# A change to a kernel

A Trainium2 kernel in raw Bass. Each change is traced through the code before it is run; then its result is given, and at the end why.

## The inputs

From the reference program:

~~~python
D_MODEL = 1024
BATCH = 1
SEQ = 256
DEPTH = 1
N_HEADS = 8
HEAD_DIM = 64
ATTN_WIDTH = N_HEADS * HEAD_DIM
ATTN_SCALE = HEAD_DIM ** -0.5
IDX_HEADS = 8
IDX_DIM = 64
IDX_SCALE = (IDX_HEADS ** -0.5) * (IDX_DIM ** -0.5)
TOPK_MAX = 256
Q_BLOCK = 128
CONV_CH = 512
CONV_WIDTH = 31
N_BRANCH = 2
N_BUCKETS = 32
MAX_DISTANCE = 128
N_EXPERTS = 32
TOP_K_EXPERTS = 4
D_EXPERT = 1024
SWIGLU_LIMIT = 7.0
SWIGLU_ALPHA = 1.702
PLE_DIM = 256
LN_EPS = 1e-5
DEEPNORM_ALPHA = (2 * DEPTH) ** 0.25
DEEPNORM_BETA = (8 * DEPTH) ** -0.25
IN_SPLITS = [ATTN_WIDTH, ATTN_WIDTH, ATTN_WIDTH, IDX_HEADS * IDX_DIM, IDX_DIM, IDX_HEADS,
             2 * CONV_CH, D_MODEL, D_MODEL]
IN_COLS = sum(IN_SPLITS)
kernel_name = "hybrid_dsa_conformer_moe_block"
_drawn_inputs = setup_inputs
def setup_inputs(seed: int = 0) -> dict:
    key = jax.random.key(seed)
    ks = jax.random.split(key, 26)
    f32 = jnp.float32
    def nrm(k, shape, fan_in, scale=1.0):
        return jax.random.normal(k, shape, f32) * (scale * fan_in ** -0.5)
    def small(k, shape, s=0.02):
        return jax.random.normal(k, shape, f32) * s
    L = DEPTH
    return {
        "x": jax.random.normal(ks[0], (BATCH, SEQ, D_MODEL), f32),
        "p": jax.random.normal(ks[1], (DEPTH, BATCH, SEQ, PLE_DIM), f32),
        "w_in": nrm(ks[2], (L, D_MODEL, IN_COLS), D_MODEL),
        "b_in": small(ks[3], (L, IN_COLS)),
        "w_o_attn": nrm(ks[4], (L, ATTN_WIDTH, D_MODEL), ATTN_WIDTH),
        "w_dw": nrm(ks[5], (L, CONV_WIDTH, CONV_CH), CONV_WIDTH),
        "b_dw": small(ks[6], (L, CONV_CH)),
        "conv_ln_g": 1.0 + small(ks[7], (L, CONV_CH)),
        "conv_ln_b": small(ks[8], (L, CONV_CH)),
        "w_o_conv": nrm(ks[9], (L, CONV_CH, D_MODEL), CONV_CH),
        "w_out": nrm(ks[10], (L, D_MODEL, D_MODEL), D_MODEL, DEEPNORM_BETA),
        "ln1_g": 1.0 + small(ks[11], (L, D_MODEL)),
        "ln1_b": small(ks[12], (L, D_MODEL)),
        "w_router": nrm(ks[13], (L, D_MODEL, N_EXPERTS), D_MODEL),
        "b_router": small(ks[14], (L, N_EXPERTS), 0.01),
        "w_gate_up": nrm(ks[15], (L, N_EXPERTS, D_MODEL, 2 * D_EXPERT), D_MODEL),
        "b_gate_up": small(ks[16], (L, N_EXPERTS, 2 * D_EXPERT)),
        "w_down": nrm(ks[17], (L, N_EXPERTS, D_EXPERT, D_MODEL), D_EXPERT, DEEPNORM_BETA),
        "b_down": small(ks[18], (L, N_EXPERTS, D_MODEL)),
        "w_ple_gate": nrm(ks[19], (L, D_MODEL, D_MODEL), D_MODEL),
        "w_ple_proj": nrm(ks[20], (L, PLE_DIM, D_MODEL), PLE_DIM, DEEPNORM_BETA),
        "ln2_g": 1.0 + small(ks[21], (L, D_MODEL)),
        "ln2_b": small(ks[22], (L, D_MODEL)),
        "rel_bias": small(ks[23], (N_BUCKETS, N_HEADS), 0.5),
    }
def setup_inputs(seed=0):
    import zlib
    import numpy as np
    out = dict(_drawn_inputs(seed))
    spreads = {}
    factors = {'b_dw': 3.281,
     'conv_ln_g': 4.217,
     'conv_ln_b': 4.547,
     'b_router': 3.382,
     'b_gate_up': 8.0,
     'b_down': 6.627,
     'ln2_g': 2.748,
     'ln2_b': 2.828}
    for name, (base, spread) in spreads.items():
        noise = np.random.default_rng([zlib.crc32(name.encode()), seed]).standard_normal(out[name].shape)
        drawn = base * np.exp(spread * noise) if base else spread * noise
        out[name] = __import__('jax').numpy.asarray(drawn.astype(out[name].dtype))
    for name, factor in factors.items():
        out[name] = (out[name] * factor).astype(out[name].dtype)
    return out
~~~

## The kernel

This version passes the check below. Parts that the changes do not touch are left out, as marked.

~~~python
import concourse.bass as bass
from concourse import mybir
from contextlib import ExitStack
import math
import numpy as np
D, S, P = 1024, 256, 128
NT = S // P
KD = D // P
H, HD = 8, 64
TOPK = min(256, S // 4)
IDX_SCALE = (8 ** -0.5) * (64 ** -0.5)
CW, CC = 31, 512
TAPS = 6
assert (CW - 1) % TAPS == 0
NB = 32
NE, TOPE = 32, 4
PD = 256
CAP = 64
WIDE = 2 * CAP
# ... lines 20 to 22 left out
NEG = -1.0e30
BELOW = -3.0e38
TAKEN = -3.4e38
NOT_THERE = 3.4e38
NMORE = (S - WIDE) // CAP
# ... lines 28 to 33 stand in the diff
ES = 11
SLOT = 2048
PAIR = 2 * SLOT
VK = 256 + 72
FRONT = ([("in", QI0, 256), ("in", QI0 + 256, 256), ("in", V0, VK), ("in", KI0, 0)]
# ... lines 39 to 53 left out
def further_passes():
    return np.stack([np.repeat(WIDE + CAP * np.arange(NMORE), NE), np.tile(np.arange(NE), NMORE)], axis=1).astype(np.float32)
# ... lines 56 to 58 left out
    def up(self, k=1):
        self.n += k
        return self.n
def program(nc, x, xT, pT, w_in, consts1, consts2, b_in, w_oa, w_oc, w_out,
            w_gu, w_dn, b_dn, w_pg, w_pp, ln2g, ln2b, relb, out, table):
    F32, I32 = mybir.dt.float32, mybir.dt.int32
    ALU, ACT, AX = mybir.AluOpType, mybir.ActivationFunctionType, mybir.AxisListType
    ctx = ExitStack()
    with ctx:
        def sb(name, shape, dt=F32):
# ... lines 69 to 75 stand in the diff
            return arena[:, at:at + n]
        x1 = view(0, 2048).rearrange("p (t d) -> p t d", t=NT)
        x_sb = x1
        SC = 2048
# ... lines 80 to 92 left out
        spare_row = view(SC + 2048, SLOT)
        XT = view(SC, 1024).rearrange("p (k q c) -> p k q c", k=KD, q=2)
        ysb = view(SC + 1024, 512)
        h_gate, h_up, sg = (view(SC + 2048 + 512 * j, 512) for j in range(3))
        gt, up, act = h_gate, h_up, h_gate
# ... lines 98 to 106 left out
        ring = view(RING, NS * SLOT).rearrange("p (n s) -> p n s", n=NS)
        EX = RING + NS * SLOT
# ... lines 109 to 131 left out
        ident, upper, ones = view(o, P), view(o + 2 * P, P), view(o + 3 * P, P)
# ... lines 133 to 143 left out
        ln1_col = view(o, 2 * KD)
# ... lines 145 to 155 left out
        assert o + 88 >= EX + 5 * PAIR + 512 + NE + 51 + 784 + S
        mv = view(o + 88, 4).rearrange("p (t h) -> p t h", t=NT)
        rstd = view(o + 92, 2)
        epsc = view(o + 94, 1)
        o += 95
        NEP = NE + 2
        mask = view(o, NT * NEP).rearrange("p (t e) -> p t e", t=NT)
        gate = view(o + 68, NT * NEP).rearrange("p (t e) -> p t e", t=NT)
        slot1 = view(o + 136, NT * NEP).rearrange("p (t e) -> p t e", t=NT)
        rl = view(o + 204, NT * NE).rearrange("p (t e) -> p t e", t=NT)
        o += 268
        selg = view(o, 512).rearrange("p (q t h c) -> p q t h c", q=2, t=NT, h=2)
        need = view(o + 512, 1)[0:MORE, :]
        place = view(o + 513, LIST)[0:MORE, :]
# ... lines 170 to 176 stand in the diff
        picked = sb("picked", [P, NT, NE])
        more = sb("more", [1, LIST + 1], I32)
        wide = sb("wide", [1, NE], I32)
        total = [[bank[2 * t + n] for n in range(2)] for t in range(NT)]
# ... lines 181 to 184 left out
        arrived = [sem(f"slot{i}_arrived") for i in range(NS)]
# ... lines 186 to 194 left out
        v_chain = sem("v_chain")
# ... lines 196 to 218 left out
        rl_done, rl_shift, rl_exp = sem("rl_done"), sem("rl_shift"), sem("rl_exp")
        mask_ready, cum_done, more_ready = sem("mask_ready"), sem("cum_done"), sem("more_ready")
        rank_done, list_done = sem("rank_done"), sem("list_done")
        wide_ready = sem("wide_ready")
# ... lines 223 to 228 stand in the diff
        g2_out = sem("g2_out")
        gu_done = sem("gu_done")
        h_out = sem("h_out")
        t_done, t_read = sem("t_done"), sem("t_read")
# ... lines 233 to 243 left out
        def wslot(i):
            return ring[:, (i + 1) % NS, :]
        def front_slot(i, size):
            return view(RING + (i + 1) % NS * SLOT, size)
# ... lines 248 to 256 left out
        def wait_chunk(eng, i):
            eng.wait_ge(arrived[i % NS], 16 * (i // NS + (i % NS not in (0, 1, 3))))
# ... lines 259 to 278 left out
        slots, slot_no, last_in = list(range(ES)), [], []
        for n in range(NMP + CPE):
            i = slots.pop(0)
            last_in.append(max([m for m in range(n) if slot_no[m] == i], default=-1))
            slot_no.append(i)
            if n != PP:
                slots.append(i)
        def place_of(n):
            return ((NF - NS + 1) // 2 % (NS // 2) + slot_no[n]) % ES
# ... lines 288 to 294 left out
        for n in range(NMP + CPE):
            if n == SPARE:
                arrival.append(None)
            elif n - 1 in JOINED:
# ... lines 299 to 308 left out
        def load_pair(sp, n, e, c, piece=None):
            if n == SPARE:
                for to, at in ((spare_row, slice(SLOT, PAIR)), (slot_of(n)[:, 0:SLOT], slice(0, SLOT))):
# ... lines 312 to 320 left out
            if n == NG - 1:
                for half, done in enumerate((e_in[slot_no[n]], last_down_in)):
                    at = slice(half * SLOT, (half + 1) * SLOT)
# ... lines 324 to 358 left out
            return bank[4 * t + j][:, 0:256]
        def gather(pe, b=4, ks=range(KD)):
            for k in ks:
                for t in range(NT):
                    mm = pe.matmul(bank[b + k // 4][:, (k % 4) * P:(k % 4 + 1) * P], x1[:, t, k * P:(k + 1) * P],
# ... lines 364 to 377 stand in the diff
            for t in range(NT):
                mm = pe.transpose(to[:, t * P:(t + 1) * P], of[:, t].rearrange("p h c -> p (h c)"), ident)
            return mm
        def product(pe, to, rows, w, first, last):
            for half in range(2):
                mm = pe.matmul(to[half * CAP:(half + 1) * CAP, :], rows, w[:, half * 512:(half + 1) * 512],
                               start=first, stop=last)
            return mm
        def turn(pe, rows, to, js=range(4)):
            for j in js:
                mm = pe.transpose(to[:, j * P:(j + 1) * P], rows[:, j * P:(j + 1) * P], ident)
            return mm
        def down_rows(a, i, r):
            at = r * P + i * CAP
            return a[:, at:at + CAP]
        def combine(pe, q, first=False, last=False, done=None, rows=ysb, ts=range(NT)):
            for t in ts:
                for n in range(2):
                    a = n * CAP
                    mm = pe.matmul(total[t][n][:, :], G2[q][a:a + CAP, t * P:(t + 1) * P], rows[a:a + CAP, :],
# ... lines 398 to 401 left out
        def bias_of(e, g, f, n):
            at = g * 8 + f
            return bgu[:, bass.ds(e, 1), at:at + n].rearrange("p e f -> p (e f)").unsqueeze(2).to_broadcast([P, n, CAP])
        def by_bias(a, n):
            return a.rearrange("p (f c) -> p f c", f=n)
        def swiglu(v, e, b, of_gate, of_up, gt, up, to, two, n=None):
# ... lines 408 to 412 left out
            nc.vector.tensor_tensor(by_bias(gt, 8), by_bias(of_gate[:, :], 8), bias_of(e, 0, 0, 8), ALU.add).then_inc(sw_step, 1)
# ... lines 414 to 416 left out
            for j in range(2):
                at = slice(256 * j, 256 * j + 256)
                i = nc.vector.tensor_tensor(by_bias(up[:, at], 4), by_bias(of_up[:, at], 4), bias_of(e, 1, 4 * j, 4), ALU.add)
# ... lines 420 to 422 left out
                elif two:
# ... lines 424 to 432 left out
                nc.vector.scalar_tensor_tensor(up[:, at], up[:, at], 1.0, gt[:, at], ALU.add, ALU.mult
# ... lines 434 to 436 left out
                nc.vector.tensor_tensor(to[:, at], up[:, at], sg[:, at], ALU.mult).then_inc(act_ready, 1 + 2 * skip * j)
        def last_swiglu(v, e):
            r = e * 2
            v.wait_ge(t_done, e * 7 + 2)
            nc.vector.tensor_tensor(by_bias(gt, 8), by_bias(gate_turned[:, :], 8), bias_of(e, 0, 0, 8), ALU.add).then_inc(sw_step, 1)
# ... lines 442 to 445 left out
            nc.vector.tensor_tensor(sg, sg, gt, ALU.mult).then_inc(sw_step, 11)
            v.wait_ge(sw_step, r * 6 + 12)
            v.wait_ge(t_done, e * 7 + 3)
            for j in range(4):
                at = slice(P * j, P * j + P)
                i = nc.vector.scalar_tensor_tensor(by_bias(up[:, at], 2), by_bias(up_turned[:, at], 2), 1.0,
                                                   bias_of(e, 1, 2 * j, 2), ALU.add, ALU.add)
# ... lines 453 to 455 left out
                elif j == 3:
# ... lines 457 to 463 left out
                nc.vector.tensor_tensor(act[:, at], up[:, at], sg[:, at], ALU.mult).then_inc(act_ready, 1)
# ... lines 465 to 468 left out
        def one_hot(v, first):
            nc.vector.tensor_tensor(sel[:, :, :, :],
                                    iota_c[:, 0:CAP].unsqueeze(1).unsqueeze(1).to_broadcast([P, NT, 2, CAP]),
                                    slot1[:, :, bass.ds(first, 2)].unsqueeze(3).to_broadcast([P, NT, 2, CAP]),
                                    ALU.is_equal).then_inc(sel_ready, 1)
        def first_one_hot(v, t, done):
            nc.vector.tensor_tensor(sel[:, t, :, :], iota_c[:, 0:CAP].unsqueeze(1).to_broadcast([P, 2, CAP]),
                                    slot1[:, t, 0:2].unsqueeze(2).to_broadcast([P, 2, CAP]),
                                    ALU.is_equal).then_inc(done, 1)
        def gates_by_slot(v, first, n0):
            v.wait_ge(sel_ready, n0)
            for q in range(2):
                for t in range(NT):
                    nc.vector.tensor_tensor(
                        selg[:, q, t, :, :], sel[:, t, q:q + 1, :].to_broadcast([P, 2, CAP]),
                        gate[:, t, bass.ds(first + q, 1)].unsqueeze(2).to_broadcast([P, 2, CAP]),
                        ALU.mult).then_inc(selg_ready if (q, t) == (1, 1) else selg_part, 1)
# ... lines 486 to 488 left out
        def select_second(v, e, q):
            v.wait_ge(sgt_done, e + 1)
            nc.vector.tensor_tensor(sel_b, iota_c[:, CAP:WIDE].unsqueeze(1).to_broadcast([P, NT, CAP]),
                                    slot1[:, :, bass.ds(e, 1)].to_broadcast([P, NT, CAP]),
                                    ALU.is_equal).then_inc(selb_ready, 1)
            v.wait_ge(selb_ready, 3 * e + 1)
            nc.vector.tensor_scalar(slot1[:, :, bass.ds(e, 1)], slot1[:, :, bass.ds(e, 1)], float(CAP),
                                    None, ALU.subtract).then_inc(selb_ready, 1)
            for t in range(NT):
                nc.vector.tensor_tensor(
                    selg[:, q, t, :, :], sel_b[:, t, :].unsqueeze(1).to_broadcast([P, 2, CAP]),
                    gate[:, t, bass.ds(e, 1)].unsqueeze(2).to_broadcast([P, 2, CAP]),
                    ALU.mult).then_inc(selg_part if t == 0 else selb_ready, 1)
        def xt_part(a, k, of):
            return a.activation(XT[:, k, :, :].rearrange("p q c -> p (q c)"), of[:, (k % 4) * P:(k % 4 + 1) * P], ACT.Identity,
                                bias=ln1_col[:, KD + k:KD + k + 1], scale=ln1_col[:, k:k + 1])
        def xt_out(a, n, b0=4, whole=(True, True)):
            for b in range(2):
                a.wait_ge(gath_done, (n - 2) * 2 + (b + 4))
                if not whole[b]:
                    for k in range(4 * b, 4 * b + 4):
                        i = xt_part(a, k, bank[b0 + b])
                    i.then_inc(xt_half if b == 0 else xt_ready, 1)
                    continue
                a.activation(XT[:, 4 * b:4 * b + 4, :, :], bank[b0 + b][:, :].rearrange("p (k q c) -> p k q c", k=4, q=2),
                             ACT.Identity).then_inc(xt_half if b == 0 else xt_ready, 1)
# ... lines 515 to 518 left out
        with nc.Block() as block:
            @block.sync
            def _(sp):
# ... lines 522 to 532 left out
                for i in range(2, NF):
# ... lines 534 to 536 left out
                    if i >= NS:
                        sp.wait_ge(*front_used(i - NS))
# ... lines 539 to 542 left out
                    if flat is w_in:
                        sp.dma_start(front_slot(i, size).rearrange("p (q m) -> p q m", q=4),
                                     runs.rearrange("(q p m) -> p q m", q=4, p=P)).then_inc(arrived[i % NS], 16)
                    else:
                        sp.dma_start(wslot(i)[:, 0:size], runs.rearrange("(p m) -> p m", p=P)
                                     ).then_inc(arrived[i % NS], 16)
# ... lines 549 to 566 left out
                for n in range(2):
                    sp.dma_start(ysb[n * CAP:n * CAP + NE, :], b_dn[:, n * 512:(n + 1) * 512]).then_inc(bias_rows, 16)
# ... lines 569 to 607 left out
            def _(g):
                n = Tally()
                g.memset(ident, 0.0).then_inc(consts, 1)
                g.memset(upper, 1.0).then_inc(consts, 1)
# ... lines 612 to 614 left out
                g.memset(mask[:, :, :], 0.0).then_inc(consts, 1)
                g.memset(gate[:, :, :], 0.0).then_inc(consts, 1)
                g.memset(slot1[:, :, :], 0.0).then_inc(consts, 1)
                g.iota(iota_c, [[1, WIDE]], base=1, channel_multiplier=0,
# ... lines 619 to 622 left out
                g.affine_select(out=ident, in_=ident, compare_op=ALU.not_equal, fill=1.0, base=0,
                                pattern=[[-1, P]], channel_multiplier=1).then_inc(consts, 1)
                g.affine_select(out=upper, in_=upper, compare_op=ALU.is_gt, fill=0.0, base=0,
# ... lines 626 to 638 left out
                for h in range(0, H, 2):
                    g.tensor_tensor(bias[:, h:h + 2, :], bias[:, h:h + 2, :],
                                    amask.unsqueeze(1).to_broadcast([P, 2, 3 * P]), ALU.add).then_inc(bias_masked, 2)
# ... lines 642 to 645 left out
            def _(pe):
# ... lines 647 to 688 left out
                for t in range(NT):
                    mm = pe.transpose(bank[5][:, t * P:(t + 1) * P], ki_rows[:, t, :], ident)
# ... lines 691 to 741 left out
                def turn_probs(h):
                    if h >= 2:
                        pe.wait_ge(pt_out, h - 1)
                    for j, at in enumerate((0, P, 2 * P)):
                        mm = pe.transpose(bank[4 + h % 2][:, j * P:(j + 1) * P], logit[:, h, at:at + P], ident)
# ... lines 747 to 758 left out
                pe.matmul(bank[7][:, 0:2 * NE], ones, route_sum[:, :], start=True, stop=True).then_inc(sums_done, 1)
# ... lines 760 to 800 left out
                def turn_res(t, j):
# ... lines 802 to 804 left out
                    for k in range(2):
                        mm = pe.transpose(turn_bank(t, j)[:, k * P:(k + 1) * P],
                                          res[:, t, (2 * j + k) * P:(2 * j + k + 1) * P], ident)
# ... lines 808 to 830 left out
                pe.matmul(bank[6][:, 0:NE], upper, mask[:, 0, 0:NE], start=True, stop=True).then_inc(cum_done, 1)
# ... lines 832 to 834 left out
                pe.wait_ge(sel_half, 1)
                pe.matmul(bank[6][:, NE:2 * NE], ones, mask[:, 0, 0:NE], start=True, stop=False)
                pe.wait_ge(res_ready, 8)
                first_gather(pe, 0, range(2))
# ... lines 839 to 845 stand in the diff
                    for t in range(NT):
                        mm = pe.matmul(bank[5][j * NE:(j + 1) * NE, 0:1], mask[:, t, 0:NE], ones[:, 0:1],
                                       start=(t == 0), stop=(t == NT - 1))
                mm.then_inc(cum_done, 1)
                pe.wait_ge(sel_ready, 1)
# ... lines 851 to 855 left out
                def rank_further():
                    pe.matmul(bank[6][0:MORE, RANK:RANK + 1], upper[0:MORE, 0:MORE], need, start=True, stop=True
# ... lines 858 to 867 left out
                def row_of(e, k, w):
                    return spare_row if (e, k) == (0, 7) else w[:, k % 2 * SLOT:(k % 2 + 1) * SLOT]
# ... lines 870 to 876 left out
                def use_gate_up(e, q, weights, wait_xt=False, ends=False):
                    def part(k, g, w):
                        return product(pe, (gate_sum, up_sum)[g], XT[:, k, q, :], w[:, g * 1024:(g + 1) * 1024],
                                       k == 0, k == KD - 1)
                    for k in range(KD - 2):
                        if k % 2 == 0:
                            w = weights(k // 2)
                        if wait_xt and k == 1:
                            first_gather(pe, 1, range(2, 4))
# ... lines 886 to 892 stand in the diff
                        of = w[:, k % 2 * SLOT:(k % 2 + 1) * SLOT]
                        part(k, 0, of)
                        mm = part(k, 1, of)
                        if k % 2 == 1:
                            mm.then_inc(chunk_used, 1)
                        elif wait_xt:
# ... lines 899 to 904 left out
                    if wait_xt:
                        pe.wait_ge(xt_ready, 1)
                    for g in range(2):
                        if g and ends:
                            pe.wait_ge(last_up_in[0], 16)
                        mm = part(KD - 2, g, w[:, 0:SLOT])
# ... lines 911 to 915 left out
                        part(KD - 1, g, spare_row if wait_xt else w[:, SLOT:PAIR]).then_inc(gu_done, 1)
# ... lines 917 to 931 left out
                def first_round(e, q, weights, ks):
                    for k in ks:
# ... lines 934 to 936 left out
                        for g, to in enumerate((gate_sum, up_sum)):
                            product(pe, to, XT[:, k, q, :], w[:, g * 1024:(g + 1) * 1024], k == 0, False)
                def by_moved_row(to, rows, w):
                    for half, of in enumerate((spare_row_moved, w[:, 1536:2048])):
                        mm = pe.matmul(to[half * CAP:(half + 1) * CAP, :], rows, of, start=False, stop=True)
                    return mm
                def use_gate_up_twice(e, q, weights, ahead):
                    for k in range(KD):
# ... lines 945 to 955 left out
                        if k >= ahead:
                            for g, to in enumerate((gate_sum, up_sum)):
                                if (e, k, g) == (0, KD - 1, 1):
                                    mm = by_moved_row(to, XT[:, k, q, :], w)
                                else:
                                    mm = product(pe, to, XT[:, k, q, :], w[:, g * 1024:(g + 1) * 1024], k == 0, k == KD - 1)
# ... lines 962 to 967 left out
                def use_down(e, weights, begins=False, ends=False):
                    pe.wait_ge(sig_in, e * 2 + 2)
                    for i in range(2):
                        w = weights(4 + i)
                        for r in range(4):
# ... lines 973 to 976 left out
                            elif i == 0 and r % 2 == 0:
# ... lines 978 to 985 left out
                def use_down_twice(e, weights):
                    if e % 2 == 1 and e < NE - 1:
                        pe.wait_ge(xt_ready, e // 2 + 2)
# ... lines 989 to 1010 left out
                def next_gather(e):
                    pe.wait_ge(sel_ready, e // 2 + 2)
# ... lines 1013 to 1019 left out
                def turn_bias(to):
                    pe.wait_ge(bias_gates, 1)
                    for t in range(NT):
                        mm = pe.transpose(to[:, t * P:(t + 1) * P], gate_rows[:, t, :], ident)
# ... lines 1024 to 1035 left out
                def spread_gains(e):
                    b = WHOLE.index(e)
                    for j, to in enumerate((gate_sum, up_sum)):
                        if j:
                            pe.wait_ge(g2_out, e + 2)
                        for k in range(4):
                            at = j * KD + 4 * b + k
                            mm = pe.matmul(to[:, k * P:(k + 1) * P], ln1_col[:, at:at + 1].to_broadcast([P, P]), ident,
# ... lines 1044 to 1050 left out
                def one_round(e):
# ... lines 1052 to 1070 left out
                    elif 1 < e < NE - 1:
# ... lines 1072 to 1080 left out
                        pe.wait_ge(g2_out, e + 2)
                def two_rounds(e):
                    q = e % 2
                    weights = lambda c: pair(load_no(e, c))
                    if e and q == 0:
# ... lines 1086 to 1091 stand in the diff
                    if e == 0:
                        rank_further()
                        list_further()
                        pe.wait_ge(more_out, 1)
                        turn_bias(gate_turned)
                        pe.wait_ge(xt_ready, 1)
# ... lines 1098 to 1103 left out
                    for k in range(KD):
                        for t in range(NT):
                            mm = pe.matmul(gate_turned[:, k * CAP:(k + 1) * CAP], x1[:, t, k * P:(k + 1) * P],
# ... lines 1107 to 1122 left out
                    for t in range(NT):
                        mm = pe.transpose(gate_sum[:, t * P:(t + 1) * P],
                                          selg[:, q, t].rearrange("p h c -> p (h c)"), ident)
# ... lines 1126 to 1140 left out
                for e in range(NE):
                    if e % 2 == 0:
                        if e:
                            pe.wait_ge(xt_ready, e // 2 + 1)
# ... lines 1145 to 1155 left out
                for t in range(NT):
                    for n in range(2):
                        pe.wait_ge(h_ready, 2 * t + n + 1)
                        for k in range(4 * n, 4 * n + 4):
                            mm = pe.transpose(bank[4 + 2 * t + n][:, (k % 4) * P:(k % 4 + 1) * P],
                                              h_sb[:, t, k * P:(k + 1) * P], ident)
# ... lines 1162 to 1180 left out
                with pe.Fori(0, n_more) as r:
# ... lines 1182 to 1187 left out
                    pe.wait_ge(sel_ready, r + (NE // 2 + 1))
# ... lines 1189 to 1191 left out
                    pe.wait_ge(xt_ready, r + (NE // 2 + 1))
# ... lines 1193 to 1200 left out
                for t in range(NT):
                    for n in range(2):
                        pe.matmul(total[t][n][:, :], ident, gate[:, 0, NE:NE + 1].to_broadcast([P, 512]),
# ... lines 1204 to 1207 left out
            def _(a):
# ... lines 1209 to 1231 left out
                a.dma_start(table.rearrange("(r c) h i -> (c h) r i", c=NC),
                            tab_sb.unsqueeze(1).to_broadcast([P, P // NC, S + P])).then_inc(tab_out, 16)
# ... lines 1234 to 1281 left out
                def root(t):
                    a.wait_ge(var1, t + 1)
                    a.activation(rstd[:, t:t + 1], mv[:, t, 1:2], ACT.Sqrt, bias=epsc).then_inc(std1, 1)
# ... lines 1285 to 1288 left out
                                 ).then_inc(rt_out, 1)
                root(0)
                for t in range(NT):
                    for j in range(4):
                        turned(t, j)
# ... lines 1294 to 1307 stand in the diff
                def gates_out(e, q, of):
                    a.wait_ge(sgt_done, e + 1)
                    a.activation(G2[q], of[:, 0:S], ACT.Identity).then_inc(g2_out, 1)
                def sums_out(e):
                    a.wait_ge(gu_done, e * 2 + 1)
# ... lines 1313 to 1348 left out
                def two_rounds(e):
# ... lines 1350 to 1359 left out
                    for b in range(2):
# ... lines 1361 to 1363 left out
                        else:
                            for k in range(4):
                                at = 4 * b + k
                                i = a.activation(XT_b[:, at, :], of[:, k, :], ACT.Identity,
                                                 bias=ln1_col[:, KD + at:KD + at + 1], scale=ln1_col[:, at:at + 1])
# ... lines 1369 to 1419 left out
                for t in range(NT):
# ... lines 1421 to 1424 left out
                    a.activation(rstd[:, t:t + 1], mv[:, t, 1:2], ACT.Sqrt, bias=epsc).then_inc(std2, 1)
            @block.vector
            def _(v):
# ... lines 1428 to 1432 left out
                nc.vector.tensor_copy(relb_copies.rearrange("b (c h) -> b c h", h=H),
                                      relb_sb[:, :].unsqueeze(1).to_broadcast([NB, NC, H])).then_inc(first_ready, 1)
                v.wait_ge(small_in, 16)
                nc.vector.tensor_scalar(bq, bT_sb[:, 4:8], 0.125, None, ALU.mult).then_inc(first_ready, 1)
                for t in range(NT):
                    v.wait_ge(v_done, t + 1)
                    nc.vector.tensor_copy(ki_rows[:, t, :].rearrange("p (h d) -> p h d", h=2),
                                          bank[6 + t][:, 256:320].unsqueeze(1).to_broadcast([P, 2, 64])).then_inc(ki_rows_out, 1)
                    nc.vector.tensor_tensor(wsc[:, t, :], bank[6 + t][:, 320:VK], bwi, ALU.add).then_inc(v_chain, 1)
                v.wait_ge(v_chain, c.up(2))
                nc.vector.tensor_scalar(wsc, wsc, IDX_SCALE, None, ALU.mult).then_inc(wi_out, 1)
                v.wait_ge(late_in, 32)
                for t in range(NT):
                    nc.vector.tensor_tensor(v_sb[:, t, 0:256], bank[6 + t][:, 0:256], vb[:, 0:256], ALU.add).then_inc(v_out, 1)
                v.wait_ge(wi_out, 1)
                for h in range(H):
                    v.wait_ge(relu_out, h + 1)
                    for t, (lo, n) in enumerate(((0, P), (P, S))):
                        if h == 0:
                            i = nc.vector.tensor_scalar(score[:, lo:lo + n], relu[:, 0, lo:lo + n],
                                                        wsc[:, t, 0:1], None, ALU.mult)
                        else:
                            v.wait_ge(relu_used, 2 * h - 1 + t)
                            i = nc.vector.scalar_tensor_tensor(score[:, lo:lo + n], relu[:, h % 2, lo:lo + n],
                                                               wsc[:, t, h:h + 1], score[:, lo:lo + n],
                                                               ALU.mult, ALU.add)
# ... lines 1459 to 1471 left out
                nc.vector.tensor_scalar(amask[TOPK:P, 0:P], rest[TOPK:P, 0:P], -3.2e38, NEG, ALU.is_gt, ALU.mult
                                        ).then_inc(chosen, 1)
                nc.vector.tensor_scalar(amask[:, P:3 * P], rest[:, P:3 * P], -3.2e38, NEG, ALU.is_gt, ALU.mult
                                        ).then_inc(chosen, 1)
                v.wait_ge(tab_ready, 1)
                nc.vector.tensor_tensor(route_bias, wr_sb[:, :, :],
                                        ln1_col[:, KD:2 * KD].unsqueeze(2).to_broadcast([P, KD, NE]), ALU.mult
                                        ).then_inc(v_chain, 1)
                v.wait_ge(v_chain, c.up())
                nc.vector.tensor_tensor(wr_sb[:, :, :], wr_sb[:, :, :],
                                        ln1_col[:, 0:KD].unsqueeze(2).to_broadcast([P, KD, NE]), ALU.mult
                                        ).then_inc(v_chain, 1)
                v.wait_ge(v_chain, c.up())
                nc.vector.tensor_reduce(route_sum[:, 0:NE], wr_sb[:, :, :].rearrange("p k e -> p e k"), AX.X, ALU.add
                                        ).then_inc(sums_ready, 1)
                nc.vector.tensor_reduce(route_sum[:, NE:2 * NE], route_bias.rearrange("p k e -> p e k"), AX.X, ALU.add
                                        ).then_inc(sums_ready, 1)
                for t in range(NT):
                    v.wait_ge(v_done, t + 3)
                    nc.vector.tensor_tensor(v_sb[:, t, 256:512], bank[6 + t][:, 0:256], vb[:, 256:512], ALU.add).then_inc(v_out, 1)
                for h in range(H):
                    v.wait_ge(bias_masked, h + 1)
                    v.wait_ge(lg_done, h + 1)
                    nc.vector.tensor_tensor(logit[:, h, :], bank[4 + h % 4][:, 0:3 * P], bias[:, h, :], ALU.add
                                            ).then_inc(lg_out, 1)
                v.wait_ge(lg_out, 8)
                for t, (lo, n) in enumerate(((0, P), (P, S))):
                    nc.vector.tensor_reduce(mx[:, t, :], logit[:, :, lo:lo + n], AX.X, ALU.max).then_inc(v_chain, 1)
# ... lines 1500 to 1505 stand in the diff
                    nc.vector.tensor_tensor(u_sb[:, at, CW - 1:U], cy[:, at, :], cg[:, at, :], ALU.mult).then_inc(v_chain, 1)
                    v.wait_ge(v_chain, c.up())
                    for a in (2 * half, 2 * half + 1):
                        nc.vector.tensor_scalar(cy[:, a, :], u_sb[:, a, 0:S], dw[:, a, 0:1], cv[:, 0, a:a + 1],
                                                ALU.mult, ALU.add).then_inc(v_chain, 1)
                    c.up(2)
                    base = c.n
                    with v.Fori(0, (CW - 1) // TAPS) as i:
                        for k in range(TAPS):
                            j = i * TAPS + (k + 1)
                            for a in (2 * half, 2 * half + 1):
                                v.wait_ge(v_chain, i * (2 * TAPS) + (base - 1 + a % 2 + 2 * k))
                                nc.vector.scalar_tensor_tensor(cy[:, a, :], u_sb[:, a, bass.ds(j, S)],
                                                               dw[:, a, bass.ds(j, 1)], cy[:, a, :],
                                                               ALU.mult, ALU.add).then_inc(v_chain, 1)
                    v.wait_ge(v_chain, c.up(2 * (CW - 1)))
                    if half == 0:
# ... lines 1523 to 1525 left out
                        for t, (lo, n) in enumerate(((0, P), (P, S))):
                            nc.vector.tensor_tensor(logit[:, :, lo:lo + n], logit[:, :, lo:lo + n],
                                                    ssum[:, t, :].unsqueeze(2).to_broadcast([P, H, n]), ALU.mult
                                                    ).then_inc(probs_ready, 1)
                def sum_channels(of, done):
                    nc.vector.tensor_tensor(ch_pair, of[:, 0:2, :], of[:, 2:4, :], ALU.add).then_inc(v_chain, 1)
                    v.wait_ge(v_chain, c.up())
                    nc.vector.tensor_tensor(ch_sum, ch_pair[:, 0, :], ch_pair[:, 1, :], ALU.add).then_inc(done, 1)
                v.wait_ge(sums_done, 1)
                nc.vector.tensor_scalar(route_sum[:, 0:NE], bank[7][:, 0:NE], -1.0, None, ALU.mult).then_inc(v_chain, 1)
                nc.vector.tensor_tensor(route_sum[:, NE:2 * NE], bank[7][:, NE:2 * NE], br, ALU.add).then_inc(v_chain, 1)
# ... lines 1537 to 1539 left out
                nc.vector.tensor_scalar(mean, bank[7][:, 0:S], 1.0 / CC, None, ALU.mult).then_inc(mean_out, 1)
                v.wait_ge(mean_out, 1)
                nc.vector.tensor_tensor(cy[:, :, :], cy[:, :, :], mean.unsqueeze(1).to_broadcast([P, 4, S]),
                                        ALU.subtract).then_inc(centred, 1)
                v.wait_ge(centred, 1)
                nc.vector.tensor_tensor(cg[:, :, :], cy[:, :, :], cy[:, :, :], ALU.mult).then_inc(v_chain, 1)
                v.wait_ge(v_chain, c.up())
                sum_channels(cg, sq_ready)
                def merge(n):
                    v.wait_ge(y_done, n + 1)
                    b = bank[n % 4][:, 0:S]
                    if n < 8:
                        nc.vector.tensor_tensor(merged[:, n, :], b, sga[:, n, :], ALU.mult).then_inc(y_out, 1)
                    else:
                        m = n - 8
                        nc.vector.tensor_tensor(sgc[:, m, :], b, sgc[:, m, :], ALU.mult).then_inc(y_out, 1)
                        v.wait_ge(y_out, n + 1)
                        nc.vector.tensor_tensor(merged[:, m, :], merged[:, m, :], sgc[:, m, :], ALU.add
# ... lines 1558 to 1561 left out
                nc.vector.tensor_tensor(cy[:, :, :], cy[:, :, :], std.unsqueeze(1).to_broadcast([P, 4, S]),
                                        ALU.mult).then_inc(v_chain, 1)
                v.wait_ge(v_chain, c.up())
                for a in range(4):
                    nc.vector.tensor_scalar(cy[:, a, :], cy[:, a, :], cv[:, 1, a:a + 1], cv[:, 2, a:a + 1],
                                            ALU.mult, ALU.add).then_inc(norm_ready, 1)
                for n in range(8):
                    merge(n)
                    if n == 3:
                        v.wait_ge(csig_ready, 1)
                        v.wait_ge(norm_ready, 4)
                        nc.vector.tensor_tensor(cy[:, :, :], cy[:, :, :], cg[:, :, :], ALU.mult).then_inc(conv_ready, 1)
# ... lines 1574 to 1576 left out
                def residual(t, j):
                    at = slice(j * 256, (j + 1) * 256)
                    v.wait_ge(mix_done, 1 if t == 0 else 2 + j)
                    nc.vector.scalar_tensor_tensor(res[:, t, at], x_sb[:, t, at], ALPHA, mix_bank(t, j),
                                                   ALU.mult, ALU.add).then_inc(res_ready, 1)
# ... lines 1582 to 1584 left out
                def moments(t):
                    v.wait_ge(v_chain, c.n)
                    nc.vector.bn_aggr(mv[:, t, :], stats4[:, t, :, :]).then_inc(var1, 1)
                    v.wait_ge(var1, t + 1)
                def normalise(t, j, n):
                    at = slice(j * 256, (j + n) * 256)
                    v.wait_ge(rt_done, 4 * t + j + n)
                    nc.vector.tensor_scalar(x1[:, t, at], res[:, t, at], mv[:, t, 0:1], rstd[:, t:t + 1],
                                            ALU.subtract, ALU.mult).then_inc(x1_ready, 1)
                def one_over(t):
                    v.wait_ge(std1, t + 1)
# ... lines 1596 to 1606 stand in the diff
                    v.wait_ge(v_chain, c.up())
                    nc.vector.memset(top8[:, t, TOPE:8], NOT_THERE).then_inc(v_chain, 1)
                    v.wait_ge(v_chain, c.up())
                    nc.vector.match_replace(picked[:, t, :], top8[:, t, :], rl[:, t, :], TAKEN).then_inc(v_chain, 1)
                    v.wait_ge(v_chain, c.up())
                    nc.vector.tensor_scalar(mask[:, t, 0:NE], picked[:, t, :], TAKEN, None, ALU.is_equal
                                            ).then_inc(mask_ready, 1)
                def late_shift(t):
                    nc.vector.tensor_scalar(rl[:, t, :], rl[:, t, :], top8[:, t, 0:1], None, ALU.subtract
# ... lines 1616 to 1621 left out
                normalise(0, 2, 2)
                residual(1, 0)
                residual(1, 1)
                pick(0)
# ... lines 1626 to 1632 stand in the diff
                v.wait_ge(mask_ready, 1)
                slots(0)
                first_one_hot(v, 0, sel_half)
                residual(1, 3)
                moments(1)
                one_over(1)
                pick(1)
# ... lines 1640 to 1651 stand in the diff
                v.wait_ge(rl_exp, 1)
                nc.vector.tensor_tensor(gate[:, :, 0:NE], rl[:, :, :], mask[:, :, 0:NE], ALU.mult).then_inc(v_chain, 1)
                v.wait_ge(v_chain, c.up())
                nc.vector.tensor_reduce(rstd[:, 0:2], gate[:, :, 0:NE], AX.X, ALU.add).then_inc(v_chain, 1)
                v.wait_ge(v_chain, c.up())
                nc.vector.reciprocal(rstd[:, 0:2], rstd[:, 0:2]).then_inc(v_chain, 1)
                v.wait_ge(v_chain, c.up())
                nc.vector.tensor_tensor(gate[:, :, 0:NE], gate[:, :, 0:NE],
                                        rstd[:, 0:2].unsqueeze(2).to_broadcast([P, NT, NE]), ALU.mult
# ... lines 1661 to 1666 left out
                nc.vector.tensor_scalar(place, iota_e[0:MORE, 0:LIST], bank[6][0:MORE, RANK:RANK + 1], need, ALU.is_equal, ALU.mult
                                        ).then_inc(more_ready, 1)
                v.wait_ge(zeroed, 1)
                nc.vector.tensor_copy(gate_rows.rearrange("p t (h c) -> p t h c", h=2)[:, :, :, 0:NE],
                                      gate[:, :, 0:NE].unsqueeze(2).to_broadcast([P, NT, 2, NE])).then_inc(bias_gates, 1)
# ... lines 1672 to 1680 left out
                def take_gains(e):
                    if e in WHOLE:
# ... lines 1683 to 1685 left out
                        for t in range(NT):
                            nc.vector.tensor_tensor(x1[:, t, at], x1[:, t, at], gate_sum[:, :], ALU.mult).then_inc(x1_scaled, 1)
                        v.wait_ge(gains_spread, 2 * b + 2)
                        for t in range(NT):
                            v.wait_ge(x1_scaled, 2 * b + 1 + t)
                            nc.vector.tensor_tensor(x1[:, t, at], x1[:, t, at], up_sum[:, :], ALU.add).then_inc(x1_whole, 1)
# ... lines 1692 to 1719 left out
                with v.Fori(0, n_more) as r:
# ... lines 1721 to 1723 left out
                    nc.vector.tensor_scalar(slot1[:, :, bass.ds(e, 1)], slot1[:, :, bass.ds(e, 1)], float(CAP),
# ... lines 1725 to 1738 left out
                for n in range(2 * NT):
                    t, at = n // 2, slice((n % 2) * 512, (n % 2 + 1) * 512)
                    v.wait_ge(comb_done, n + 1)
                    nc.vector.scalar_tensor_tensor(h_sb[:, t, at].rearrange("p (r m) -> p r m", r=4),
                                                   x1[:, t, at].rearrange("p (r m) -> p r m", r=4), ALPHA,
                                                   in_rows(total[t][n % 2][:, :], 4),
                                                   ALU.mult, ALU.add).then_inc(h_ready, 1)
                c = Tally()
                for t in range(NT):
                    for j in range(4):
# ... lines 1749 to 1751 left out
                        nc.vector.tensor_tensor(pge[:, t, at], pge[:, t, at], pple[:, t, at], ALU.mult).then_inc(t_chain, 1)
                        v.wait_ge(t_chain, c.up())
                        v.wait_ge(h_ready, 2 * t + j // 2 + 1)
                        nc.vector.tensor_tensor(pge[:, t, at].rearrange("p (m r) -> p m r", r=4),
                                                pge[:, t, at].rearrange("p (m r) -> p m r", r=4),
                                                by_rows(h_sb[:, t, j // 2 * 512:(j // 2 + 1) * 512], 4)[:, j % 2 * 64:(j % 2 + 1) * 64, :],
                                                ALU.add).then_inc(t_chain, 1)
# ... lines 1759 to 1762 left out
                    nc.vector.bn_aggr(mv[:, t, :], stats4[:, t, :, :]).then_inc(var2, 1)
                    v.wait_ge(var2, t + 1)
                    v.wait_ge(ln_in, 32)
                    for j in range(2):
                        at = slice(j * 512, (j + 1) * 512)
                        nc.vector.scalar_tensor_tensor(pge[:, t, at], pge[:, t, at], mv[:, t, 0:1], lng2[:, at],
                                                       ALU.subtract, ALU.mult).then_inc(t_chain, 1)
                        if j == 0:
                            v.wait_ge(std2, t + 1)
                            nc.vector.reciprocal(rstd[:, t:t + 1], rstd[:, t:t + 1]).then_inc(t_chain, 1)
                            c.up()
                        v.wait_ge(t_chain, c.up())
                        nc.vector.scalar_tensor_tensor(pge[:, t, at], pge[:, t, at], rstd[:, t:t + 1], lnb2[:, at],
                                                       ALU.mult, ALU.add).then_inc(out_ready, 1)
# ... lines 1777 to 1840 left out
~~~

## The check

Each version is built for the chip and then run in the instruction-level simulator with its race detector on. The run must end, and the outputs must be finite and agree with the reference within bounds. A version can fail by a data race, a semaphore race, a deadlock, NaN or inf, wrong values, a read of memory that it has not written, or a refusal by the build. The simulator fills memory that was never written with NaN and refuses most reads of bytes that still belong to an earlier tile.

## Change 1, to the kernel above

~~~diff
--- before.py
+++ after.py
@@ -28,6 +28,7 @@
 MORE = NMORE * NE
 LIST = NT * P * TOPE // CAP
 RANK = 3 * NE + LIST + 1
+MARK = 1024.0
 Q0, K0, V0, QI0 = 0, 512, 1024, 1536
 KI0, WI0, CA0, CG0, GA0, GC0, IN_COLS = 2048, 2112, 2120, 2632, 3144, 4168, 5192
 NS = 12
@@ -69,7 +70,7 @@
             return ctx.enter_context(nc.sbuf_tensor(name, shape, dt))
         def sem(name):
             return ctx.enter_context(nc.semaphore(name))
-        ARENA = 31800 + NS * SLOT
+        ARENA = 31932 + NS * SLOT
         arena = sb("arena", [P, ARENA])
         bank = [ctx.enter_context(nc.psum_tensor(f"bank{i}", [P, 512], F32)) for i in range(8)]
         def view(at, n):
@@ -170,7 +171,8 @@
         iota_c = view(o + 529, WIDE)
         stats4 = view(o + 657, 48).rearrange("p (t a b) -> p t a b", t=NT, a=4)
         pT_sb = view(o + 705, 512).rearrange("p (k t) -> p k t", k=2)
-        assert o + 1217 <= ARENA
+        upper_marked, mean_scaled = view(o + 1217, P), view(o + 1345, NT)
+        assert o + 1347 <= ARENA
         sel = sb("sel", [P, 4 * CAP])[:, :].rearrange("p (t q c) -> p t q c", t=NT, q=2)
         route_sum = sb("route_sum", [P, 2 * NE])
         route_bias = view(EX + 20224, KD * NE).rearrange("p (k e) -> p k e", k=KD)
@@ -223,6 +225,7 @@
         sel_ready, selg_ready, selg_part = sem("sel_ready"), sem("selg_ready"), sem("selg_part")
         selb_ready = sem("selb_ready")
         gath_done, xt_half, xt_ready = sem("gath_done"), sem("xt_half"), sem("xt_ready")
+        xt_first = sem("xt_first")
         zeroed, bias_rows, bias_gates = sem("zeroed"), sem("bias_rows"), sem("bias_gates")
         bias_turned, bias_ready = sem("bias_turned"), sem("bias_ready")
         sgt_done = sem("sgt_done")
@@ -364,14 +367,16 @@
                                    sel[:, t, :, :], start=(t == 0), stop=(t == NT - 1))
                 if k % 4 == 3:
                     mm.then_inc(gath_done, 1)
-        def first_bank(j):
-            return bank[(2, 7, 3, 3)[j]]
+        def first_bank(k):
+            return bank[(0, 2, 7, 7, 3, 3, 3, 3)[k]]
         def first_gather(pe, t, ks):
             for k in ks:
                 if t == 1 and k in (0, 2, 4):
                     pe.wait_ge(x1_ready, 3 + k // 2)
-                mm = pe.matmul(first_bank(k // 2)[:, (k % 4) * P:(k % 4 + 1) * P], x1[:, t, k * P:(k + 1) * P],
-                               sel[:, t, :, :], start=(t == 0 and k in (0, 2, 4)), stop=(t == 1 and k in (1, 3, 7)))
+                mm = pe.matmul(first_bank(k)[:, (k % 4) * P:(k % 4 + 1) * P], x1[:, t, k * P:(k + 1) * P],
+                               sel[:, t, :, :], start=(t == 0 and k in (0, 1, 2, 4)), stop=(t == 1 and k in (0, 1, 3, 7)))
+                if t == 1 and k == 0:
+                    mm.then_inc(cum_done, 1)
                 if t == 1 and k in (1, 3, 7):
                     mm.then_inc(gath_done, 1)
         def turn_gates(pe, of, to=up_turned):
@@ -839,7 +844,7 @@
                 route(1, range(6, KD))
                 first_gather(pe, 0, range(2, KD))
                 pe.wait_ge(mask_ready, 2)
-                pe.matmul(bank[6][:, NE:2 * NE], upper, mask[:, 1, 0:NE], start=False, stop=True).then_inc(cum_done, 1)
+                pe.matmul(bank[6][:, NE:2 * NE], upper_marked, mask[:, 1, 0:NE], start=False, stop=True).then_inc(cum_done, 1)
                 for t in range(NT):
                     pe.matmul(bank[4][0:1, 0:NE], ones[:, 0:1], mask[:, t, 0:NE], start=(t == 0), stop=(t == NT - 1))
                 for j in range(NMORE):
@@ -886,7 +891,9 @@
                         if wait_xt and k == 3:
                             first_gather(pe, 1, range(4, KD))
                             rank_further()
-                        if wait_xt:
+                        if wait_xt and k == 0:
+                            pe.wait_ge(xt_first, 1)
+                        elif wait_xt:
                             pe.wait_ge(xt_half, k + 1)
                         if wait_xt and k == 5:
                             first_gates()
@@ -1086,6 +1093,7 @@
                         turn_gates(pe, selg[:, 0]).then_inc(sgt_done, 1)
                     if e == 0:
                         first_gather(pe, 1, range(2, KD))
+                        pe.wait_ge(xt_first, 1)
                         pe.wait_ge(xt_half, 4)
                         first_gates()
                     embedded(e)
@@ -1294,14 +1302,13 @@
                 root(1)
                 a.wait_ge(late_in, 32)
                 a.wait_ge(gath_done, 1)
-                for k in (0, 1):
-                    xt_part(a, k, first_bank(0)).then_inc(xt_half, 1)
+                xt_part(a, 1, first_bank(1)).then_inc(xt_half, 2)
                 a.wait_ge(rl_shift, 2)
                 a.activation(rl[:, :, :], rl[:, :, :], ACT.Exp).then_inc(rl_exp, 1)
                 for j in range(1, 3):
                     a.wait_ge(gath_done, j + 1)
                     for k in ((2, 3), range(4, KD))[j - 1]:
-                        xt_part(a, k, first_bank(k // 2)).then_inc(xt_half if k < KD - 1 else xt_ready, 1)
+                        xt_part(a, k, first_bank(k)).then_inc(xt_half if k < KD - 1 else xt_ready, 1)
                 a.activation(stats4[:, 0, 0, 0:1], epsc, ACT.Sigmoid)
                 top = nc.cur_bb
                 flag = a.alloc_register("act_two_rounds")
@@ -1500,6 +1507,8 @@
                     v.wait_ge(v_chain, c.up())
                     nc.vector.tensor_scalar(mx[:, t, :], mx[:, t, :], -1.0, None, ALU.mult).then_inc(max_ready, 1)
                 v.wait_ge(consts, 12)
+                nc.vector.scalar_tensor_tensor(upper_marked, ident, -MARK, upper, ALU.mult, ALU.add).then_inc(v_chain, 1)
+                v.wait_ge(v_chain, c.up())
                 for half in range(2):
                     at = slice(2 * half, 2 * half + 2)
                     v.wait_ge(tile_out, 16 + 4 * half)
@@ -1596,11 +1605,13 @@
                     nc.vector.reciprocal(rstd[:, t:t + 1], rstd[:, t:t + 1]).then_inc(v_chain, 1)
                     v.wait_ge(v_chain, c.up())
                 def pick(t):
+                    nc.vector.tensor_tensor(mean_scaled[:, t:t + 1], mv[:, t, 0:1], rstd[:, t:t + 1], ALU.mult).then_inc(v_chain, 1)
+                    v.wait_ge(v_chain, c.up())
+                    nc.vector.scalar_tensor_tensor(rl[:, t, :], route_sum[:, 0:NE], mean_scaled[:, t:t + 1],
+                                                   route_sum[:, NE:2 * NE], ALU.mult, ALU.add).then_inc(v_chain, 1)
+                    v.wait_ge(v_chain, c.up())
                     v.wait_ge(rl_done, t + 1)
-                    nc.vector.scalar_tensor_tensor(rl[:, t, :], route_sum[:, 0:NE], mv[:, t, 0:1], bank[t][:, 0:NE],
-                                                   ALU.mult, ALU.add).then_inc(v_chain, 1)
-                    v.wait_ge(v_chain, c.up())
-                    nc.vector.scalar_tensor_tensor(rl[:, t, :], rl[:, t, :], rstd[:, t:t + 1], route_sum[:, NE:2 * NE],
+                    nc.vector.scalar_tensor_tensor(rl[:, t, :], bank[t][:, 0:NE], rstd[:, t:t + 1], rl[:, t, :],
                                                    ALU.mult, ALU.add).then_inc(v_chain, 1)
                     v.wait_ge(v_chain, c.up())
                     nc.vector.max(top8[:, t, :], rl[:, t, :]).then_inc(v_chain, 1)
@@ -1626,7 +1637,7 @@
                 late_shift(0)
                 residual(1, 2)
                 def slots(t):
-                    nc.vector.scalar_tensor_tensor(slot1[:, t, 0:NE], bank[6][:, t * NE:(t + 1) * NE], 1.0,
+                    nc.vector.scalar_tensor_tensor(slot1[:, t, 0:NE], bank[6][:, t * NE:(t + 1) * NE], 1.0 + MARK * t,
                                                    mask[:, t, 0:NE], ALU.add, ALU.mult).then_inc(v_chain, 1)
                     v.wait_ge(v_chain, c.up())
                 v.wait_ge(cum_done, 1)
@@ -1640,12 +1651,17 @@
                 normalise(1, 0, 1)
                 v.wait_ge(cum_done, 2)
                 v.wait_ge(mask_ready, 2)
-                slots(1)
-                first_one_hot(v, 1, sel_ready)
+                nc.vector.scalar_tensor_tensor(sel[:, 1, :, :], bank[6][:, NE:NE + 2].unsqueeze(2).to_broadcast([P, 2, CAP]), 1.0 + MARK,
+                                               iota_c[:, 0:CAP].unsqueeze(1).to_broadcast([P, 2, CAP]),
+                                               ALU.add, ALU.is_equal).then_inc(sel_ready, 1)
                 v.wait_ge(cum_done, 3)
                 nc.vector.tensor_scalar(wide[:, :], bank[4][0:1, 0:NE], float(CAP), None, ALU.is_gt
                                         ).then_inc(wide_ready, 1)
                 nc.vector.tensor_tensor(need, bank[5][0:MORE, 0:1], above, ALU.is_gt).then_inc(more_ready, 1)
+                v.wait_ge(cum_done, 4)
+                nc.vector.tensor_scalar(XT[:, 0, :, :].rearrange("p q c -> p (q c)"), first_bank(0)[:, 0:P], ln1_col[:, 0:1],
+                                        ln1_col[:, KD:KD + 1], ALU.mult, ALU.add).then_inc(xt_first, 1)
+                slots(1)
                 normalise(1, 1, 1)
                 late_shift(1)
                 normalise(1, 2, 2)
~~~

### Trace

1. The diff in order.
 - `MARK = 1024.0` is new.
 - `ARENA` grows by 132 columns.
 - `upper_marked` (128 columns) and `mean_scaled` (2) are new views at `o + 1217` and `o + 1345`.
 - Semaphore `xt_first` is new.
 - `first_bank` now takes k: k=0 in bank 0, k=1 in bank 2, k=2,3 in bank 7, k=4..7 in bank 3. Start and stop flags follow, and t=1, k=0 increments `cum_done`.
 - The t=1 rank matmul takes `upper_marked`.
 - `use_gate_up` waits on `xt_first` at k=0; `two_rounds` adds the same wait.
 - ScalarE writes only XT k=1, incrementing `xt_half` by 2.
 - VectorE builds `upper_marked`.
 - `pick` is reassociated.
 - `slots` adds `1.0 + MARK * t`.
 - `sel[:, 1]` comes straight from bank 6, VectorE writes XT k=0 from bank 0, and `slots(1)` moves after that.

2. Space. The old assert gave o + 1217 <= 31800 + NS*SLOT, so o + 1347 <= 31930 + NS*SLOT, below 31932 + NS*SLOT. In bytes the arena is (31932 + 24576) * 4 = 226032. Adding `sel` 1024, `route_sum` 256, `picked` 256, `more` 68 and `wide` 128 gives 227764, against 224 KiB = 229376. The passing arena was already 225504, above the 208 KiB left after a DMA scratch, so that reserve is evidently not deducted in full here. Other `sb` tensors could stand on left-out lines; growth is 528 bytes and 1612 remain of the 224 KiB before any reserve. No excess is shown.

3. `upper_marked`. It is `ident * -1024 + upper`, both SBUF fp32 at partition 0, which is legal. Does `consts` 12 cover both inputs? Printed: memsets of ident and upper, lines 612 to 614, memsets of mask, gate and slot1, `iota_c`, lines 619 to 622, then the two affine selects. With three memsets on 612 to 614 and one more iota on 620 to 621, ident's select is number 11 and upper's is 12. The gap is consistent with 12, but those lines are left out. The following `v.wait_ge(v_chain, c.up())` matches the single increment, and later loop bases use `c.n`, so they shift together. The PE read comes after `mask_ready` 2, which VectorE raises later than that wait.

4. Rank arithmetic. `upper[p, c]` is 1 for c > p, so the old product is the count of earlier chosen tokens. For t=1, bank 6 columns 32..63 now hold count - 1024*mask. `slots(1)` computes (bank + 1025)*mask: count + 1 when chosen, 0 otherwise. The new `sel` tests bank + 1025 == iota 1..64: count + 1 when chosen, at least 1025 when not, so it never matches there. All are small integers, exact in fp32. For t=0 the scalar stays 1.0 and `upper` is unmarked. `rank_further` still uses `upper`.

5. Operand legality. The `sel` instruction has one PSUM input broadcast to [P,2,64] and one SBUF input of the same shape. The XT instruction has one PSUM tensor and two fp32 pointer scalars. The third `pick` instruction has one PSUM input. The Trainium skill (PSUM page) allows VectorE at most one PSUM tensor input, not counting pointer scalars; all three satisfy it.

6. `pick`. Old: (rs0*mean + bank)*rstd + rs1. New: rs0*(mean*rstd) + rs1, then bank*rstd + that. The two are equal apart from rounding. Three increments of `v_chain` meet three `c.up()` waits, so each same-engine read follows a wait. `mean_scaled[:, t]` is written immediately before its read. rl is now written before `rl_done`, but its slice is read only later on VectorE and by ScalarE's Exp after `rl_shift` 2.

7. Bank 0 before the gather. Logits of t=0 lie in `bank[0][:, 0:NE]`; could the k=0 matmul with start destroy them? PE waits `sel_half` 1 before `first_gather(pe, 0, range(2))`. VectorE raises it after `pick(0)`, whose bank read is followed by `v_chain` waits. `res_ready` 8 also covers every residual's PSUM read. `turn_bank` is left out; the logits had to survive in bank 0 while t=1 blocks were being turned, so nothing points to a user there.

8. Accumulation flags. Banks 0, 2, 7 and 3 each start at t=0 on k=0, 1, 2, 4. k=3 and k=5..7 find cleared bits in other columns and overwrite; t=1 adds. Stops are at k=0, 1, 3, 7. Between the two passes the printed PE lines write banks 4, 5 and 6 and `route(1, ...)`, whose logits are read from bank 1. Nothing disturbs bank 0.

9. `cum_done`: bank 6 t=0 gives 1, t=1 gives 2, the counts 3, gather t=1 k=0 gives 4. Does VectorE's wait for 4 close a cycle? The matmul needs `sel_ready` 1 and `x1_ready` 3. VectorE raises `x1_ready` 3 in `normalise(1, 0, 1)` and `sel_ready` in the direct `sel` line, both before the wait. The call with range(2) falls on left-out lines 851 to 855, where remaining uses start at k=2. `wide` and `need` are also issued before the wait. No cycle is seen.

10. Bank conflicts. While VectorE reads bank 0, PE writes bank 2 (k=1); ScalarE reads bank 2. Both differ from bank 0. Bank 0's later use as `total[0][0]` comes after PE waits `xt_first`, in either path.

11. Moved `slots(1)`: can `rank_further` write bank 6 while VectorE still reads it? `need` raises `more_ready` before `slots(1)` now, so that wait alone no longer protects the read. In `use_gate_up` at k=3, `first_gather(pe, 1, range(4, KD))` precedes it and waits `x1_ready` 5; in `two_rounds`, `first_gather(pe, 1, range(2, KD))` precedes it with the same wait. `x1_ready` 4 and 5 come from `normalise(1, 1, 1)` and `normalise(1, 2, 2)`, after `slots(1)` has waited on its own `v_chain`. This closes it.

12. XT and `xt_half`. k=1 gives 2, k=2..6 bring it to 7, as before; waits k + 1 for k = 1..5 are met by the right write, and k=0 has `xt_first`. `two_rounds` waits `xt_first` and `xt_half` 4. VectorE writes XT k=0 after the PE point that formerly released ScalarE closely behind it, so earlier PE readers of those bytes are past. VectorE's later reads before its `rl_exp` wait were unordered with ScalarE's old write, so they do not overlap it. `ln1_col` was already read by VectorE for the router. Later `xt_out` rewrites of XT follow PE gathers issued after the `xt_first` wait.

13. Weighing. No fault is found. The riskiest new access is `slots(1)` reading bank 6 after `need` has been signalled; `x1_ready` 5 in `first_gather` closes it. What remains open is the exact `consts` count and left-out bank assignments. The forecast is a pass.

Verdict before the run: it passes the check (chance of passing: 85 in 100).

### Result

The version passed the check. It also gave the right result on a Trainium2 chip.

## Why change 1 passed

A near version failed with a data race:

~~~text
PsumBankConflict: PSUM bank conflict (core 0): DVE READ(bank2) and the earlier PE WRITE(bank2) both use PSUM bank 2, partitions 0-31, and nothing orders them: the earlier instruction is PE instruction #590 and engine DVE is only synchronized with PE instructions through #589.
Prior Instruction I-1310 :  PE Matmult out=[dt.float32@bank2_set+128:[[512, 128], [1, 128]]] in=[dt.float32@sel_set+128:[[256, 128], [1, 128]], dt.float32@arena_set+1152:[[56508, 128], [1, 128]]] start_tensor_calc=False stop_tensor_calc=True tile_size=(128, 128) tile_position=(0, 0)  update:S[gath_done]++1
[cut]
~~~

From that version to this one:

~~~diff
--- before.py
+++ after.py
@@ -368,12 +368,12 @@
                 if k % 4 == 3:
                     mm.then_inc(gath_done, 1)
-        def first_bank(j):
-            return bank[(2, 7, 3, 3)[j]]
+        def first_bank(k):
+            return bank[(0, 2, 7, 7, 3, 3, 3, 3)[k]]
         def first_gather(pe, t, ks):
             for k in ks:
                 if t == 1 and k in (0, 2, 4):
                     pe.wait_ge(x1_ready, 3 + k // 2)
-                mm = pe.matmul(first_bank(k // 2)[:, (k % 4) * P:(k % 4 + 1) * P], x1[:, t, k * P:(k + 1) * P],
-                               sel[:, t, :, :], start=(t == 0 and k in (0, 2, 4)), stop=(t == 1 and k in (1, 3, 7)))
+                mm = pe.matmul(first_bank(k)[:, (k % 4) * P:(k % 4 + 1) * P], x1[:, t, k * P:(k + 1) * P],
+                               sel[:, t, :, :], start=(t == 0 and k in (0, 1, 2, 4)), stop=(t == 1 and k in (0, 1, 3, 7)))
                 if t == 1 and k == 0:
                     mm.then_inc(cum_done, 1)
@@ -1303,5 +1303,5 @@
                 a.wait_ge(late_in, 32)
                 a.wait_ge(gath_done, 1)
-                xt_part(a, 1, first_bank(0)).then_inc(xt_half, 2)
+                xt_part(a, 1, first_bank(1)).then_inc(xt_half, 2)
                 a.wait_ge(rl_shift, 2)
                 a.activation(rl[:, :, :], rl[:, :, :], ACT.Exp).then_inc(rl_exp, 1)
@@ -1309,5 +1309,5 @@
                     a.wait_ge(gath_done, j + 1)
                     for k in ((2, 3), range(4, KD))[j - 1]:
-                        xt_part(a, k, first_bank(k // 2)).then_inc(xt_half if k < KD - 1 else xt_ready, 1)
+                        xt_part(a, k, first_bank(k)).then_inc(xt_half if k < KD - 1 else xt_ready, 1)
                 a.activation(stats4[:, 0, 0, 0:1], epsc, ACT.Sigmoid)
                 top = nc.cur_bb
~~~

The change splits the first gather's k=0 and k=1 between two readers on different engines: VectorE now evacuates k=0 after `v.wait_ge(cum_done, 4)`, while ScalarE evacuates k=1 after `a.wait_ge(gath_done, 1)`. PE raises `cum_done` at t=1, k=0 and then issues the k=1 matmul at once, with no wait for VectorE's read. So the two blocks must not share a bank.

The line that keeps this right is `return bank[(0, 2, 7, 7, 3, 3, 3, 3)[k]]`: k=0 goes to bank 0 and k=1 to bank 2. The flags `k in (0, 1, 2, 4)` give bank 2 its own first matmul.

In the near version `first_bank(k // 2)` put both in bank 2. Its message names a VectorE read of bank 2 against the PE matmul with output `bank2_set+128`, update `gath_done`, start and stop False and True: the t=1, k=1 matmul. VectorE was synchronized only through #589, likely the k=0 matmul that raises `cum_done`; the conflicting one is #590. Columns 0..127 and 128..255 are disjoint, but the rule, stated by the Trainium skill's PSUM page and enforced by the message, goes by bank and quadrant. The chip run of the passing version gave the right result; no chip run of the near version is shown.

The trace in hindsight. The forecast was right. Step 10 decided it: VectorE reads bank 0 while PE writes bank 2, and ScalarE reads bank 2. Step 13 instead ranked `slots(1)` on bank 6 as riskiest; that access is closed by `x1_ready` 5 as step 11 says, but the near version broke at the bank shared by k=0 and k=1, which step 10 had covered.

Recounted: 31932 + 24576 = 56508 columns, matching the message's arena row; 226032 bytes, and 227764 with the listed tensors, leaving 1612 of the 224 KiB before any reserve; `xt_half` 2 + 5 = 7; `cum_done` reaches 4.

Steps 2, 3, 7, 9 and 12 leaned on left-out lines. The pass settles the space doubt, and in the simulator the `consts` count and bank 0's freedom.

To carry over. When one of two matmul outputs in a PSUM bank is handed to another engine on its own earlier semaphore, check whether TensorE still writes that bank after the signal; disjoint columns do not separate them, so give the blocks different banks or order the read.
